# A change to a kernel

A Trainium2 kernel in raw Bass. Each change is traced through the code before it is run; then its result is given, and at the end why.

## The inputs

From the reference program:

~~~python
D_MODEL = 1024
BATCH = 1
SEQ = 512
DEPTH = 2
GRID_W = 64
CTX_LEN = 256
HEAD_DIM = 64
ROPE_THETA = 10000.0
Q_BLOCK = 128
MLA_HEADS = 8
MLA_Q_RANK = 256
MLA_KV_RANK = 128
MLA_NOPE = 64
MLA_ROPE = 32
MLA_V = 64
SWA_HEADS = 8
SWA_KV_HEADS = 2
SWA_GROUP = SWA_HEADS // SWA_KV_HEADS
WINDOW = 128
DIFF_HEADS = D_MODEL // (2 * HEAD_DIM)
D_FF = 2816
ALPHA = (2 * DEPTH) ** 0.25
BETA = (8 * DEPTH) ** -0.25
LN_EPS = 1e-5
RMS_EPS = 1e-6
NEG_INF = -1e30
N_EVEN = (DEPTH + 1) // 2
N_ODD = DEPTH // 2
EVEN_Q_SIZES = (MLA_Q_RANK, SWA_HEADS * HEAD_DIM)
EVEN_KV_SIZES = (MLA_KV_RANK, MLA_ROPE, SWA_KV_HEADS * HEAD_DIM, SWA_KV_HEADS * HEAD_DIM)
EVEN_Q_COLS = sum(EVEN_Q_SIZES)
EVEN_IN = EVEN_Q_COLS + sum(EVEN_KV_SIZES)
EVEN_OUT = MLA_HEADS * MLA_V + SWA_HEADS * HEAD_DIM
DIFF_QK_COLS = DIFF_HEADS * 2 * HEAD_DIM
ODD_IN = 3 * DIFF_QK_COLS
ODD_OUT = DIFF_HEADS * 2 * HEAD_DIM
DEPTH_2 = 1
SSM_WIDTH = D_MODEL // 2
SSM_GROUP = 16
SSM_STATE = 64
DT_MIN = 1e-3
def setup_inputs(seed=0):
    out = dict(first_inputs(seed))
    for name, value in second_inputs(seed + 1).items():
        if name != "x":
            out[name + "_2"] = value
    return out
def setup_inputs(seed=0):
    import zlib
    import numpy as np
    out = dict(_drawn_inputs(seed))
    spreads = {}
    factors = {'b_mod': 7.227,
     'ln1_g': 2.992,
     'ln1_b': 2.835,
     'ln2_g': 3.077,
     'ffn_conv_b': 8.0,
     'mla_q_norm': 8.0,
     'mla_w_qb': 5.814,
     'mla_kv_norm': 8.0,
     'swa_sink': 31.842,
     'diff_lam_q1': 8.0,
     'diff_lam_k1': 5.751,
     'diff_lam_q2': 38.0,
     'diff_lam_k2': 64.0,
     'diff_subln_g': 64.0,
     'mix_norm_g_2': 2.919,
     'ssm_lam_re_2': 200.0,
     'q_norm_g_2': 29.467,
     'k_norm_g_2': 30.691,
     'cmp_pe_2': 12.269,
     'ffn_norm_g_2': 13.573,
     'ln2_b': 4.091,
     'ssm_lam_im_2': 42.776,
     'ssm_b_re_2': 57.928,
     'ssm_b_im_2': 57.464,
     'ssm_c_re_2': 57.408,
     'ssm_c_im_2': 57.296,
     'ssm_log_dt_2': 44.368}
    for name, (base, spread) in spreads.items():
        noise = np.random.default_rng([zlib.crc32(name.encode()), seed]).standard_normal(out[name].shape)
        drawn = base * np.exp(spread * noise) if base else spread * noise
        out[name] = jnp.asarray(drawn.astype(out[name].dtype))
    for name, factor in factors.items():
        out[name] = (out[name] * factor).astype(out[name].dtype)
    return out
~~~

## The kernel

This version passes the check below. Parts that the changes do not touch are left out, as marked.

~~~python
import math
from contextlib import ExitStack
import numpy as np
import concourse.bass as bass
from concourse import mybir
F32 = mybir.dt.float32
F32R = mybir.dt.float32r
I32 = mybir.dt.int32
ALU = mybir.AluOpType
ACT = mybir.ActivationFunctionType
AX_X = mybir.AxisListType.X
P = 128
D = 1024
KD = D // P
S, L = 512, 256
T = S + L
D_FF = 2816
MF = D_FF // P
GRID_W = 64
HD = 64
MLA_H, NOPE, ROPE = 8, 64, 32
MLA_D = NOPE + ROPE
SWA_H, KV_H = 8, 2
DIFF_H = 8
ALPHA = 4 ** 0.25
LN_EPS, RMS_EPS = 1e-5, 1e-6
NEG = -1e30
LAMBDA_INIT = 0.8 - 0.6 * math.exp(-0.3)
SSM_G, SSM_P, SSM_W = 32, 64, 16
SSM_T = SSM_G * SSM_P // P
CMP_BLOCK = 32
N_CMP = S // CMP_BLOCK
NSA_H = 8
VG_N = 2 * P + 3 * NSA_H
CHUNK = 1024
W_RING = 4
R_RING = 3
HALF = 12
PLAIN = ("mod", "w_qb", "w_kvb", "cmp1", "cmp2")
PS_RING = 4
ALL = ((0, S, 0), (S, L, 1))
LAT = ((0, S, 0),)
TWO_PI = 2 * math.pi
def halves():
    return ((0, range(HALF)), (1, range(HALF, MF)))
def ff_chunks(f):
    w = []
    for half, ms in halves():
        for m in ms:
            w += [("gate", f, m), ("up", f, m)]
            if f == 0:
                w += [("mod", 1, n) for n in mod1_chunks(half, m)]
        for m in range(KD):
            w += [("down", f, half, m, c) for c in range(2)]
            if f == 0:
                w += [("mod", 1, n) for n in mod1_chunks(half, m, True)]
    return w
def mod1_chunks(half, m, down=False):
    if down:
        step = HALF - 1 + m if half == 0 else None
    else:
        step = m - 1 if half == 0 else m - 1 + KD
    steps_ = MF - 1 + KD
    return range(0) if step is None or step < 0 else range(48 * step // steps_, 48 * (step + 1) // steps_)
IN2 = ([("u", m) for m in range(4)] + [("cb", m) for m in range(4)]
       + [(w, m) for m in range(4) for w in ("cc", "cx")] + [("q2", m) for m in range(4)]
       + [(w, g) for w in ("kc", "vc", "ksel", "kwin") for g in range(KV_H)]
       + [("vg", c) for c in range(3)])
EARLY = 2 * KD
# ... lines 70 to 76 stand in the diff
    return [40 + i // 6] if i % 6 == 0 else []
def mod_streams(layer, n):
    return 1 if layer == 1 and n >= 16 else 2
def keys_at_state_tile(i):
    rest = IN2[4:-3]
    return rest[len(rest) * i // SSM_T:len(rest) * (i + 1) // SSM_T]
def plan_weights():
    w = [("even_in", 0), ("even_in", 1)]
    for n in range(2, 11):
        w += [("even_in", n), ("mod", 0, EARLY + n - 2)]
    w += [("mod", 0, n) for n in range(SUMMED, 40)] + [("w_qb", 0), ("w_qb", 1), ("w_kvb",)]
    w += [("mod", 0, n) for n in range(40, 48)]
    w += [("mix0", m) for m in range(KD)] + ff_chunks(0)
    w += [("diff_in", n) for n in range(24)] + [("mix1", m) for m in range(KD)] + ff_chunks(1)
    w += [("in2",) + key for key in IN2]
    w += [("cmp1", which, k) for which in range(2) for k in range(4)] + [("cmp2",)]
    for m in range(KD):
        w += [("mg", m, b) for b in range(3)] + [("glu", m), ("ycy", m)]
    w += [("mix2", m) for m in range(KD)] + ff_chunks(2)
    return w
def chunk_floats(key):
    if key[0] == "down" and key[4] == 1:
        return ((HALF if key[2] == 0 else MF - HALF) - 8) * P
    if key[0] == "in2" and key[1] == "vg":
        return VG_N * (3 if key[2] < 2 else 2)
    return {"w_qb": 768, "cmp2": 384}.get(key[0], CHUNK)
PARAMS = [("c", 16), ("b_mod", 96), ("ln1_g", 16), ("ln1_b", 16), ("ln2_g", 16), ("ln2_b", 16),
          ("conv_w", 2 * 3 * MF), ("conv_b", 2 * MF), ("q_norm", 2), ("kv_norm", 1), ("sink", 8),
          ("lam", 4 * HD), ("subln", 1), ("mix_g", 8), ("ffn_g", 8), ("lam_re", 16), ("lam_im", 16),
          ("log_dt", 16), ("ssm_d", 4), ("conv2", 12), ("qn", 1), ("kn", 3), ("pe", 32)]
CONSTS = [("ident", 128), ("rot64", 128), ("rot32", 32), ("cos64", S), ("sin64", S),
          ("before", 128), ("after", 128), ("ones", 1), ("cmp_mask", 64),
          ("head_rows", 8), ("m1024", 128), ("m64", 128)]
def columns(table):
    at, out = 0, {}
    for name, n in table:
        out[name] = (at, n)
        at += n
    return out, at
P_AT, P_N = columns(PARAMS)
C_AT, C_N = columns(CONSTS)
def build(nc, io, known):
    wplan = plan_weights()
    w_index = {k: n for n, k in enumerate(wplan)}
    splits = [k for k in wplan if k[0] not in PLAIN]
    s_index = {k: n for n, k in enumerate(splits)}
    with ExitStack() as ctx:
        def sb(name, shape, dt=F32):
            return ctx.enter_context(nc.sbuf_tensor(name, shape, dt))
        X = sb("X", [P, KD, T])
        H_N, Y_N = 2 * KD * T, 27 * T
        h_at = nc.sbuf_base
        H32 = sb("H32", [P, H_N])
        y_at = nc.sbuf_base
        Y = sb("Y", [P, Y_N])
        HS = nc.alloc_sbuf_tensor_at("HS", [P, H_N], F32R, offset=h_at)
        YS = nc.alloc_sbuf_tensor_at("YS", [P, Y_N], F32R, offset=y_at)
        W = sb("W", [P, W_RING, CHUNK])
        WS = sb("WS", [P, R_RING, 2, CHUNK], F32R)
        C = sb("C", [P, C_N])
        PR = sb("PR", [P, P_N])
        MOD = sb("MOD", [P, 2, 48, 2])
        silu_c = sb("silu_c", [P, KD, 2])
        stat = sb("stat", [P, 128])
        MSUM = sb("MSUM", [P, 2, P])
        MPROD = sb("MPROD", [P, 4, P])
        DECAY = sb("DECAY", [P, SSM_T])
        eps = sb("eps", [P, 3])
        PS = [ctx.enter_context(nc.psum_tensor(f"PS{i}", [P, 1024], F32)) for i in range(PS_RING)]
        def const(name, rows=slice(0, P)):
            a, n = C_AT[name]
            return C[rows, a:a + n]
        def par(name, lo=0, n=None, rows=slice(0, P)):
            a, m = P_AT[name]
            return PR[rows, a + lo:a + lo + (m - lo if n is None else n)]
        def sem(name):
            return ctx.enter_context(nc.semaphore(name))
        act_step = sem("act_step")
        activated = sem("activated")
        input_made = sem("input_made")
# ... lines 157 to 194 left out
        pool_step = sem("pool_step")
# ... lines 196 to 398 left out
        def _(pe):
# ... lines 400 to 447 left out
            def modulation(layer, m):
                chunk = ("mod", layer, m)
                early = layer == 0 and m < EARLY
                direct = not by_gpsimd(layer, m)
# ... lines 452 to 473 left out
                else:
                    for s in range(mod_streams(layer, m)):
                        ins = mm(PS[slot(chunk)][:, s:s + 1], MSUM[:, s if mod_streams(layer, m) == 2 else m % 2, :],
# ... lines 477 to 610 left out
            for n in range(EARLY):
# ... lines 612 to 614 left out
            modulation(0, EARLY)
            for n in range(3, 11):
# ... lines 617 to 621 left out
                modulation(0, EARLY + n - 2)
# ... lines 623 to 957 left out
        def _(act):
# ... lines 959 to 990 left out
            def layer_norm(key, n, then=None):
# ... lines 992 to 999 left out
                layer = int(key[-1])
                for k in range(KD):
                    act.wait_ge(normed, value("normed", (key, k)))
                    act.activation(X[:, k, 0:n], X[:, k, 0:n], ACT.Identity,
                                          bias=par(g, 8 * layer + k, 1)).then_inc(biased, one("biased", (key, k)))
# ... lines 1005 to 1091 left out
            for n, key in enumerate(EVEN_JOBS):
# ... lines 1093 to 1111 left out
                if 2 <= n < 10:
                    more_weights(("mod", 0, EARLY + n - 2))
# ... lines 1114 to 1268 left out
                                             accum_out=stat[:, at + 2:at + 3])
                    ins.then_inc(psum_drained[slot((u, "scores", 0))], 1)
                if n >= 2:
                    j = n - 2
                    u = NSA_UNITS[j]
                    w = (u[2] + 1) * P
                    if j >= 2:
                        act.wait_ge(psum_filled[slot((NSA_UNITS[j - 2], "out"))], turn((NSA_UNITS[j - 2], "out")))
                    act.wait_ge(psum_filled[slot((u, "turned"))], turn((u, "turned")))
                    ps = PS[slot((u, "turned"))]
                    both = NPT[j % 2].rearrange("p (b c) -> p b c", b=2)[:, :, 0:w]
                    act.activation(both, ps[:].rearrange("p (b c) -> p b c", b=2)[:, :, 0:w],
                                              ACT.Copy).then_inc(psum_drained[slot((u, "turned"))], 1)
            act.wait_ge(branches_split, value("branches_split"))
            def round_mix(m):
                round_input("mg", m, MXT[:, m % 2, :], MXS[:, 0, m, :])
            for m in range(KD):
                if m >= 1:
                    act.wait_ge(input_made, value("input_made", ("mg", m - 1)))
                for b in range(3):
                    copy_out(("mg", m, b), MG[:, b, :], n=S, func=ACT.Sigmoid)
                    more_weights(("mg", m, b))
                copy_out(("glu", m, 1), MG[:, 3, :], n=S, func=ACT.Sigmoid)
                more_weights(("glu", m))
                if m:
                    round_mix(m - 1)
                more_weights(("ycy", m))
            round_mix(KD - 1)
            for m in range(KD):
                more_weights(("mix2", m))
                if m:
                    square("ffn_norm", m - 1)
            square("ffn_norm", KD - 1)
            rms("ffn_norm")
            feed_forward(2, S)
        @block.gpsimd
        def _(pool):
            def link(ins):
                n = steps["pool_step"] = steps["pool_step"] + 1
                ins.then_inc(pool_step, 1)
                pool.wait_ge(pool_step, n)
            def scale_residual(layer_key, k_key, n):
                pool.wait_ge(input_ready, value("input_ready", (layer_key, KD - 1)))
                for k in range(KD):
                    ins = pool.tensor_scalar(X[:, k, 0:n], X[:, k, 0:n], ALPHA, None, ALU.mult)
                ins.then_inc(residual_scaled, one("residual_scaled", k_key))
                pool.wait_ge(residual_scaled, value("residual_scaled", k_key))
            pool.memset(eps[:, 0:1], LN_EPS)
            pool.memset(eps[:, 2:3], 1.0)
            pool.memset(eps[:, 1:2], RMS_EPS).then_inc(constants_set, one("constants_set"))
            def mod_products(layer, n):
                key = ("mod", layer, n)
                pool.wait_ge(weights_landed[w_slot(*key)], w_turn(*key))
                w = W[:, w_slot(*key), :].rearrange("p (k c) -> p k c", c=P)
                taken = [k for k in wplan[:w_index[key]] if k[0] == "mod" and by_gpsimd(*k[1:])]
                two = mod_streams(layer, n) == 2
                before = (taken[-1] if two or n == 16 else taken[-2]) if taken else None
                for s in range(mod_streams(layer, n)):
                    total = MSUM[:, s if two else n % 2, :]
                    for h in range(2):
                        c = silu_c[:, 4 * h:4 * h + 4, s:s + 1].broadcast_to((P, 4, P))
                        link(pool.tensor_tensor(MPROD[:], w[:, 4 * h:4 * h + 4, :], c, ALU.mult))
                        link(pool.tensor_tensor(MPROD[:, 0:2], MPROD[:, 0:2], MPROD[:, 2:4], ALU.add))
                        if h == 0:
                            if s == 0 and before:
                                pool.wait_ge(psum_filled[slot(before)], turn(before))
                            link(pool.tensor_tensor(total, MPROD[:, 0], MPROD[:, 1], ALU.add))
                        else:
                            link(pool.tensor_tensor(MPROD[:, 0], MPROD[:, 0], MPROD[:, 1], ALU.add))
                            ins = pool.tensor_tensor(total, total, MPROD[:, 0], ALU.add)
                            if s + 1 < mod_streams(layer, n):
                                link(ins)
                ins.then_inc(mod_summed, one("mod_summed", key))
                pool.wait_ge(mod_summed, value("mod_summed", key))
            pool.wait_ge(condition_ready, value("condition_ready"))
            scale_residual("even", "mix0", T)
            for n in range(EARLY, 40):
                if by_gpsimd(0, n):
                    mod_products(0, n)
            pool.wait_ge(rope_done, value("rope_done", ("kr",)))
            pool.wait_ge(psum_filled[slot(("qm", 0))], turn(("qm", 0)))
            pool.tensor_copy(KM[64:96, :, :], KR[64:96, :].unsqueeze(1).broadcast_to((32, MLA_H, T))).then_inc(shared_key_spread, one("shared_key_spread"))
            pool.wait_ge(shared_key_spread, value("shared_key_spread"))
            for n in range(40, 48):
                mod_products(0, n)
            for n in range(48):
                if n == 5:
                    scale_residual(0, ("down", 0), T)
                if by_gpsimd(1, n):
                    mod_products(1, n)
            scale_residual("diff", "mix1", T)
            scale_residual(1, ("down", 1), S)
            pool.wait_ge(phasor_parts, value("phasor_parts"))
            for ri in range(2):
                pool.wait_ge(psum_drained[slot(("b_turned", ri))], turn(("b_turned", ri)))
            for i in range(SSM_T):
                if i >= 2:
                    pool.wait_ge(states_ready, value("states_ready", i - 2))
                er, ei = (SB_[:, 10 * (i % 2) + c, :].rearrange("p (a b) -> p a b", b=32) for c in range(2))
                a = [EA[:, c, i, :].unsqueeze(2).broadcast_to((P, 16, 32)) for c in range(2)]
                b = [EB[:, c, i, :].unsqueeze(1).broadcast_to((P, 16, 32)) for c in range(2)]
                tmp = ETMP.rearrange("p (a b) -> p a b", b=32)
                pool.tensor_tensor(er, a[0], b[0], ALU.mult)
                link(pool.tensor_tensor(tmp, a[1], b[1], ALU.mult))
                link(pool.tensor_tensor(er, er, tmp, ALU.subtract))
                pool.tensor_tensor(ei, a[0], b[1], ALU.mult)
                link(pool.tensor_tensor(tmp, a[1], b[0], ALU.mult))
                pool.tensor_tensor(ei, ei, tmp, ALU.add).then_inc(phasors, one("phasors", i))
                pool.wait_ge(phasors, value("phasors", i))
        @block.vector
        def _(dve):
            def link(ins):
                n = steps["dve_step"] = steps["dve_step"] + 1
                ins.then_inc(dve_step, 1)
                dve.wait_ge(dve_step, n)
            tt, ts, stt = dve.tensor_tensor, dve.tensor_scalar, dve.scalar_tensor_tensor
            def modulation(layer, n):
                dve.wait_ge(psum_filled[slot(("mod", layer, n))], turn(("mod", layer, n)))
                ns = mod_streams(layer, n)
                ts(MOD[:, layer, n, 0:ns], PS[slot(("mod", layer, n))][:, 0:ns], par("b_mod", 48 * layer + n, 1),
                   None, ALU.add).then_inc(psum_drained[slot(("mod", layer, n))], 1)
                if n in (15, 39):
                    dve.wait_ge(psum_drained[slot(("mod", layer, n))], turn(("mod", layer, n)))
                    sc = MOD[:, layer, n - 7:n + 1, 0:ns]
                    link(ts(sc, sc, 1.0, None, ALU.add))
            def more_weights(chunk):
                for n in parts_due(steps["split"], chunk):
                    dve.wait_ge(weights_rounded, n + 1)
                    c, f = w_index[splits[n]], chunk_floats(splits[n])
                    tt(WS[:, n % R_RING, 1, 0:f], W[:, c % W_RING, 0:f],
                       WS[:, n % R_RING, 0, 0:f].bitcast(F32), ALU.subtract).then_inc(weights_split, 1)
                    steps["split"] = n + 1
            def modulate(layer, half, rngs, k, key, before=None):
                if before:
                    before(k)
                if k >= 3:
                    dve.wait_ge(input_ready, value("input_ready", (key, k - 3)))
                for lo, n, s in rngs:
                    ins = ts(HTMP[:, k % 3, lo:lo + n], X[:, k, lo:lo + n],
                             MOD[:, layer, 24 * half + 8 + k, s:s + 1],
                             MOD[:, layer, 24 * half + k, s:s + 1], ALU.mult, ALU.add)
                ins.then_inc(input_made, one("input_made", (key, k)))
            def input_rest(key, k, n):
                dve.wait_ge(input_rounded, value("input_rounded", (key, k)))
                h = h_parts(n)
                tt(h[:, 1, k, :], HTMP[:, k % 3, 0:n], h[:, 0, k, :].bitcast(F32), ALU.subtract)\
                    .then_inc(input_ready, one("input_ready", (key, k)))
            def rope(key, dst, rows=slice(0, P), tab="64", tmp=None):
                tmp = ROT[:, 0:S] if tmp is None else tmp
                cos, sin = ((const("cos64", rows), const("sin64", rows)) if tab == "64"
                            else (ROPE32[rows, 0, :], ROPE32[rows, 1, :]))
                dve.wait_ge(psum_filled[slot((key, "rot"))], turn((key, "rot")))
                ps = PS[slot((key, "rot"))]
                tt(tmp[rows], ps[rows, 0:S], sin, ALU.mult).then_inc(psum_drained[slot((key, "rot"))], 1)
                link(tt(dst, dst, cos, ALU.mult))
                tt(dst, dst, tmp[rows], ALU.add).then_inc(rope_done, one("rope_done", key))
                dve.wait_ge(rope_done, value("rope_done", key))
            def residual(key, scaled, rngs, gate, chunks):
                if scaled is not None:
                    dve.wait_ge(residual_scaled, value("residual_scaled", scaled))
                for m in range(KD):
                    mods = mod1_chunks(0, m, True) if key == ("down", 0, 0) else range(0)
                    if len(chunks(m)) == 2:
                        more_weights(chunks(m)[0])
                    dve.wait_ge(psum_filled[slot(key + (m,))], turn(key + (m,)))
                    if key[0] == "down" and key[2] == 1:
                        dve.wait_ge(psum_drained[slot(("down", key[1], 0, m))], turn(("down", key[1], 0, m)))
                    ps = PS[slot(key + (m,))]
# ... lines 1437 to 1447 left out
            def layer_norm(key, n, after):
                layer, g = int(key[-1]), key[:3] + "_g"
                dve.wait_ge(psum_drained[slot(({"ln1": ("mix%d" % layer,), "ln2": ("down", layer, 1)}[key[:3]]) + (KD - 1,))], turn(({"ln1": ("mix%d" % layer,), "ln2": ("down", layer, 1)}[key[:3]]) + (KD - 1,)))
# ... lines 1451 to 1460 left out
                for k in range(KD + 2):
                    if k < KD:
                        stt(X[:, k, 0:n], X[:, k, 0:n], par(g, 8 * layer + k, 1), R[:, 0:n],
# ... lines 1464 to 1703 left out
            for n in range(EARLY):
# ... lines 1705 to 1716 left out
            for n in range(11):
                if n < 10:
                    more_weights(("even_in", n))
                if n >= 2:
                    modulation(0, EARLY + n - 2)
                if 2 <= n < 10:
                    more_weights(("mod", 0, EARLY + n - 2))
# ... lines 1724 to 2124 left out
def kernel(**inputs):
# ... lines 2126 to 2132 left out
    early = tiles(i["w_mod"][0][:, 0:P * EARLY]).reshape(P, KD, EARLY, P).transpose(0, 2, 1, 3)
# ... lines 2134 to 2147 left out
~~~

## The check

Each version is built for the chip and then run in the instruction-level simulator with its race detector on. The run must end, and the outputs must be finite and agree with the reference within bounds. A version can fail by a data race, a semaphore race, a deadlock, NaN or inf, wrong values, a read of memory that it has not written, or a refusal by the build. The simulator fills memory that was never written with NaN and refuses most reads of bytes that still belong to an earlier tile. The race detector takes semaphore waits and drains, with what follows from them, as order. Queue order serves between TensorE's matmuls and transposes, except in the row-tile case below; on another engine it does not order a compute instruction's write after an earlier compute instruction's read, whatever the distance. It also counts as data races, when nothing orders them, two engines on one PSUM bank and 32-partition quadrant, reads included; two matmuls from different row tiles of one tiling mode into one bank and quadrant; and two Pool instructions in which different Q7 cores both read or both write the same 16 partitions, the cores being counted from each operand's start partition. A wait on an engine's compute instruction covers its earlier compute instructions. Most reads of SBUF or PSUM bytes last written under another tensor's name are refused, padding included.

## Change 1, to the kernel above

~~~diff
--- before.py
+++ after.py
@@ -70,7 +70,9 @@
 EARLY_VECTOR = (1, 3, 6, 9, 11, 14)
 SUMMED = EARLY + 9
 def by_gpsimd(layer, n):
-    return n >= (SUMMED if layer == 0 else 16) or (n % 2 == 1 and (layer == 1 or n > EARLY))
+    if layer == 0:
+        return EARLY < n < SUMMED and n % 2 == 1
+    return n >= 16 or n % 2 == 1
 def mod0_at_unit(i):
     return [SUMMED + i // 3] if i % 3 == 0 and SUMMED + i // 3 < 40 else []
 def mod0_at_mla_unit(i):
~~~

### Trace

1. The single hunk rewrites `by_gpsimd` for layer 0.
   - Before: `n >= SUMMED` or an odd n above EARLY.
   - After: `EARLY < n < SUMMED and n % 2 == 1`.
   - The layer 1 rule keeps its value. No allocation, shape or bank number is edited.
   - Users visible in the text are `direct` in the PE `modulation`, the `taken` list and loops on Pool, the ring W, MSUM, MPROD, `mod_summed`, `weights_landed` and `psum_filled`.

2. Sets by hand: EARLY = 2*8 = 16 and SUMMED = 25.
   - Before, layer 0 gave 17, 19, 21, 23 and 25 to 47, or 27 chunks.
   - After, it gives 17, 19, 21, 23 only.
   - Layer 1 is odd n below 16 plus 16 to 47 on both sides.
   - So 25 to 47 of layer 0 become `direct = not by_gpsimd(layer, m)` on PE.

3. Is the direct path legal for those chunks? Even chunks 18 to 24 of layer 0 and even chunks below 16 of layer 1 already have `direct` true with two streams. `mod_streams(0, n)` is 2 for every n, and "mod" is in `PLAIN`, so no split is expected. The shapes match those of 18 to 24. The operands themselves stand in omitted lines (452 to 473). Nothing printed contradicts this path.

4. First Pool loop: `for n in range(EARLY, 40): if by_gpsimd(0, n): mod_products(0, n)`. It follows the predicate. Trips at 17, 19, 21 and 23 run; 25 to 39 are skipped. For 19, `taken[-1]` is 17, so the MSUM overwrite waits for PE's matmul of 17. At 23 the predecessor is 21. These four keep their pairing with PE reads of MSUM.

5. Second Pool loop: `for n in range(40, 48): mod_products(0, n)`. It carries no test. All eight calls still run although `by_gpsimd(0, 40)` to `by_gpsimd(0, 47)` are now False. Each call waits `weights_landed[w_slot(*key)]`, reads all of `W[:, w_slot(*key), :]` in eight-block form (two halves, two streams, so four multiply instructions), writes MPROD and MSUM, and increments `mod_summed`.

6. Do the stray sums collide on MSUM? At n = 40, `taken` ends at ("mod",0,23), and Pool waits for its `psum_filled` before writing the total. For 41 to 47 `before` is again 23, but PE no longer reads MSUM for 40 to 46. The Pool writes are separated by `link` and by the closing `mod_summed` wait. At layer 1, n = 1, `taken[-1]` is 23 as well, and the Pool queue has already waited its own 47. MSUM stays ordered.

7. Does `mod_summed` end with wrong counts? `one` and `value` are defined in omitted lines; Pool makes the increments in its own program order, with a wait after each. The printed lines show no mismatch.

8. What protects the W slot while Pool reads it? W_RING is 4. Plan order puts ("mod",0,40) to ("mod",0,47) back to back, so chunk 44 takes the slot of 40, 45 that of 41, and 47's slot goes to mix0 number 3. Before the change PE's matmul of chunk 40 used MSUM, thus followed Pool's sum, and Pool was the reader of W. Now PE reads W directly, and its completion carries no dependency on Pool. The releasing wait of the DMA issuer is in omitted lines; releasing a direct chunk on PE's matmul, as the predicate describes, leaves Pool's read uncovered.

9. Could another wait order it? Pool's first wait for 40 is `weights_landed`, which precedes the reads and orders nothing after them. The downstream consumers, DVE `modulation` and the attention units, wait on `psum_filled` from PE. No printed consumer waits for `mod_summed` of 40. The DMA of 44 therefore may write the slot while Pool's multiplies of 40 read it. The Trainium skill says engines synchronise only through semaphores and that unsynchronised concurrent access is a real hazard.

10. Does the stray reader hang? Its `weights_landed` threshold is still reached, since the loads happen, and 23's `psum_filled` is reached. Late arrival lets the wait pass with a larger count, with newer bytes in the slot. Those sums feed no output, so values would not reveal it.

11. Ranking: the unguarded Pool reads of W for 40 to 47 against the refills four chunks later come first, as a data race on SBUF. Values look unharmed and no cycle is visible. The remaining doubt is the omitted release condition. The forecast is a data race.

Verdict before the run: it fails with a data race (chance of passing: 8 in 100).

### Result

The version failed with a data race.

~~~text
RaceCondition: Single-core race (core 0)
WRITE(W) without proper synchronization with prior op READ(W) which is Pool instruction #81, but this WRITE is only synchronized with Pool instructions through #73. The current op is SDMA packets on HWDGE queue of SP (qSPDynamicHW) engines 0,1,2,3,4,5,6,7,8,9,10,11,12,13,14,15 (#49 on engine 0).
Prior Instruction I-19696 :  PL TensorTensor wait:S[pool_step]>=59 out=[dt.float32@MPROD_set:[[512, 128], [1, 512]]] in=[dt.float32@W_set+2048:[[4096, 128], [1, 512]], dt.float32@silu_c_set+1:[[16, 128], [2, 4], [0, 128]]] op=AluOpType.mult  update:S[pool_step]++1
Current Instruction I-142 :  SP DMACopy wait:S[psum_filled3]>=59 out=[dt.float32@W_set+2048:[[4096, 128], [1, 1024]]] in=[dt.float32@in_weights_set+5505024:[[1024, 128], [1, 1024]]] queue=qSPDynamicHW mode=Copy oob_is_err=True cce_op=AluOpType.bypass single_packet=False ant_dge_precooked=True  update:S[weights_landed2]+=16
~~~

## Trying a fix

Steps 5, 8 and 9 found it. Pool #81, waiting `pool_step` 59 (four chunks of 13, plus 7), is chunk 40's first stream-1 multiply, reading slot 2. SP's DMA of ("mod", 0, 44), plan position 42, waits only `psum_filled3`. The second Pool loop must obey `by_gpsimd`.

~~~diff
--- before.py
+++ after.py
@@ -1353,5 +1353,6 @@
             pool.wait_ge(shared_key_spread, value("shared_key_spread"))
             for n in range(40, 48):
-                mod_products(0, n)
+                if by_gpsimd(0, n):
+                    mod_products(0, n)
             for n in range(48):
                 if n == 5:
~~~

With the guard, Pool forms no sums for chunks 40 to 47, so PE is the only reader of those slots and its `psum_filled` should cover each refill. The `mod_summed` increments and `pool_step` links disappear together with their waits. Layer 1 still waits for chunk 23 before rewriting MSUM. The remaining risk is a left-out line that relied on Pool's former order, or the direct path at chunks 25 to 47; both look unlikely. Chance of passing: 88 in 100.

The patched version passed the check.

The patched version passed, though it was not run on a chip. The run confirms that the untested Pool loop caused the race; it does not show whether the extra sums were harmless. The patch cures the fault and adds no wait: `by_gpsimd(0, n)` is false from 40 to 47, so no Pool read remains there. It gives up nothing of the change. The other printed loops over `mod_products` already carry the test. The forecast guessed at left-out lines for PE's direct path and said so.

## Why change 1 failed

A ring slot may be refilled when a wait covers each of its readers. A wait on PE's matmul covers Pool's reads if that matmul itself comes after them. Before the change PE multiplied out of `MSUM`, so it likely followed `mod_summed`; that wait is left out. `direct` removed this link while the loop kept Pool as a reader.

The overlap could occur on a chip, where engines synchronise only through semaphores. The stray sums are apparently dead, as layer 1 overwrites `MSUM`, so outputs are likely unharmed (not run).

The trace in hindsight. The forecast was right, by the real cause. Step 5 found the loop without the test, and step 8 followed the slot from chunk 40 to chunk 44; the message gives that pair. The counts hold when redone: 27 chunks before and 4 after, four large multiplies per call, and chunk 47 at index 45 giving its slot to mix0 number 3 at index 49.

Step 8 rested on the left-out release wait, and on left-out lines for PE reading `W` directly. The message settles the first: the DMA waits on `psum_filled3`. The patched version's pass bears out the direct path of step 3. Neither run settles step 10's harmless values, since the failing version stopped at the race.

To carry over. When a predicate that assigns work to an engine changes, check every loop that does that work without calling the predicate, and whether the buffer's refill still waits on something that follows that engine's reads.
